# A change to a kernel

A Trainium2 kernel in Tile. Each change is traced through the code before it is run; then its result is given, and at the end why.

## The reference

~~~python
import math
import jax, jax.numpy as jnp
from jax import lax
import numpy as np
D_MODEL = 2048
BATCH = 1
SEQ = 512
DEPTH = 1
EPS = 1e-6
MLA_HEADS = 8
QK_NOPE_DIM = 128
QK_ROPE_DIM = 64
V_HEAD_DIM = 128
QK_HEAD_DIM = QK_NOPE_DIM + QK_ROPE_DIM
Q_LORA_RANK = 512
KV_LORA_RANK = 512
MLA_WIDTH = MLA_HEADS * V_HEAD_DIM
CONV_GROUPS = 8
CONV_GROUP_DIM = 128
CONV_WIDTH = CONV_GROUPS * CONV_GROUP_DIM
MIX_WIDTH = MLA_WIDTH + CONV_WIDTH
CONV_KERNEL = 3
ROPE_THETA = 10000.0
Q_BLOCK = 128
IN_SPLITS = (Q_LORA_RANK, KV_LORA_RANK, QK_ROPE_DIM, CONV_WIDTH, CONV_WIDTH, CONV_WIDTH)
IN_WIDTH = sum(IN_SPLITS)
D_FF = 5632
kernel_name = "hymba_mla_shortconv_convffn_encoder_block"
def rmsnorm(x, g):
    xf = x.astype(jnp.float32)
    y = xf * lax.rsqrt(jnp.mean(xf * xf, axis=-1, keepdims=True) + EPS)
    return (y * g.astype(jnp.float32)).astype(x.dtype)
def conv3_centred(h, w):
    hp = jnp.pad(h, ((0, 0), (1, 1), (0, 0)))
    return hp[:, :-2] * w[0] + hp[:, 1:-1] * w[1] + hp[:, 2:] * w[2]
def rope_tables(seq, dim, dtype):
    pos = jnp.arange(seq, dtype=jnp.float32)
    inv_freq = 1.0 / (ROPE_THETA ** (jnp.arange(0, dim, 2, dtype=jnp.float32) / dim))
    ang = pos[:, None] * inv_freq[None, :]
    return jnp.cos(ang).astype(dtype), jnp.sin(ang).astype(dtype)
def apply_rope(x, cos, sin):
    half = x.shape[-1] // 2
    x1, x2 = x[..., :half], x[..., half:]
    c = cos[None, :, None, :]
    s = sin[None, :, None, :]
    return jnp.concatenate([x1 * c - x2 * s, x1 * s + x2 * c], axis=-1)
def dense_bidirectional_attention(q, k, v):
    b, s, h, dqk = q.shape
    dv = v.shape[-1]
    nb = s // Q_BLOCK
    scale = 1.0 / math.sqrt(dqk)
    qb = q.reshape(b, nb, Q_BLOCK, h, dqk).transpose(1, 0, 2, 3, 4)
    def one_block(q_blk):
        scores = jnp.einsum('bqhd,bkhd->bhqk', q_blk, k).astype(jnp.float32) * scale
        probs = jax.nn.softmax(scores, axis=-1).astype(v.dtype)
        return jnp.einsum('bhqk,bkhd->bqhd', probs, v)
    out = lax.map(one_block, qb)
    return out.transpose(1, 0, 2, 3, 4).reshape(b, s, h, dv)
def setup_inputs(seed: int = 0) -> dict:
    key = jax.random.key(seed)
    ks = jax.random.split(key, 20)
    f32 = jnp.float32
    def w(k, shape, fan_in):
        return jax.random.normal(k, shape, f32) * (fan_in ** -0.5)
    def gain(k, shape):
        return 1.0 + 0.02 * jax.random.normal(k, shape, f32)
    L = DEPTH
    return {
        "x": jax.random.normal(ks[0], (BATCH, SEQ, D_MODEL), f32),
        "attn_norm_g": gain(ks[1], (L, D_MODEL)),
        "w_in": w(ks[2], (L, D_MODEL, IN_WIDTH), D_MODEL),
        "q_a_norm_g": gain(ks[3], (L, Q_LORA_RANK)),
        "kv_a_norm_g": gain(ks[4], (L, KV_LORA_RANK)),
        "w_q_b": w(ks[5], (L, Q_LORA_RANK, MLA_HEADS * QK_HEAD_DIM), Q_LORA_RANK),
        "w_kv_b": w(ks[6], (L, KV_LORA_RANK, MLA_HEADS * (QK_NOPE_DIM + V_HEAD_DIM)), KV_LORA_RANK),
        "sc_conv_w": w(ks[7], (L, CONV_KERNEL, CONV_WIDTH), CONV_KERNEL),
        "out_norm_attn_g": gain(ks[8], (L, MLA_WIDTH)),
        "out_norm_conv_g": gain(ks[9], (L, CONV_WIDTH)),
        "w_o": w(ks[10], (L, MIX_WIDTH, D_MODEL), MIX_WIDTH),
        "ffn_norm_g": gain(ks[11], (L, D_MODEL)),
        "w_ffn_up": w(ks[12], (L, D_MODEL, 2 * D_FF), D_MODEL),
        "ffn_conv_w": w(ks[13], (L, CONV_KERNEL, 2 * D_FF), CONV_KERNEL),
        "ffn_conv_b": 0.01 * jax.random.normal(ks[14], (L, 2 * D_FF), f32),
        "w_ffn_down": w(ks[15], (L, D_FF, D_MODEL), D_FF),
        "final_norm_g": gain(ks[16], (D_MODEL,)),
    }
def reference(x, attn_norm_g, w_in, q_a_norm_g, kv_a_norm_g, w_q_b, w_kv_b,
              sc_conv_w, out_norm_attn_g, out_norm_conv_g, w_o, ffn_norm_g,
              w_ffn_up, ffn_conv_w, ffn_conv_b, w_ffn_down, final_norm_g):
    b, s, _ = x.shape
    cos, sin = rope_tables(s, QK_ROPE_DIM, x.dtype)
    split_points = list(np.cumsum(IN_SPLITS)[:-1])
    for l in range(DEPTH):
        h = rmsnorm(x, attn_norm_g[l])
        z = h @ w_in[l]
        c_q, c_kv, k_rope, gate_b, gate_c, sc_h = jnp.split(z, split_points, axis=-1)
        q = (rmsnorm(c_q, q_a_norm_g[l]) @ w_q_b[l]).reshape(b, s, MLA_HEADS, QK_HEAD_DIM)
        q = jnp.concatenate([q[..., :QK_NOPE_DIM], apply_rope(q[..., QK_NOPE_DIM:], cos, sin)], axis=-1)
        kv = (rmsnorm(c_kv, kv_a_norm_g[l]) @ w_kv_b[l]).reshape(b, s, MLA_HEADS, QK_NOPE_DIM + V_HEAD_DIM)
        k_nope, v = kv[..., :QK_NOPE_DIM], kv[..., QK_NOPE_DIM:]
        k_pe = apply_rope(k_rope[:, :, None, :], cos, sin)
        k = jnp.concatenate([k_nope, jnp.broadcast_to(k_pe, (b, s, MLA_HEADS, QK_ROPE_DIM))], axis=-1)
        attn = dense_bidirectional_attention(q, k, v).reshape(b, s, MLA_WIDTH)
        y_conv = gate_b * conv3_centred(gate_c * sc_h, sc_conv_w[l])
        merged = jnp.concatenate([rmsnorm(attn, out_norm_attn_g[l]),
                                  rmsnorm(y_conv, out_norm_conv_g[l])], axis=-1)
        x = x + merged @ w_o[l]
        h = rmsnorm(x, ffn_norm_g[l])
        u = conv3_centred(h @ w_ffn_up[l], ffn_conv_w[l]) + ffn_conv_b[l]
        g, val = u[..., :D_FF], u[..., D_FF:]
        x = x + (jax.nn.silu(g) * val) @ w_ffn_down[l]
    return rmsnorm(x, final_norm_g)
_first_inputs = setup_inputs
def setup_inputs(seed=0):
    import zlib
    import numpy as np
    out = dict(_first_inputs(seed))
    spreads = {}
    factors = {'q_a_norm_g': 5.785,
     'kv_a_norm_g': 3.702,
     'out_norm_attn_g': 5.523,
     'out_norm_conv_g': 5.283,
     'ffn_norm_g': 5.075,
     'ffn_conv_b': 8.0,
     'final_norm_g': 2.907}
    for name, (base, spread) in spreads.items():
        noise = np.random.default_rng([zlib.crc32(name.encode()), seed]).standard_normal(out[name].shape)
        drawn = base * np.exp(spread * noise) if base else spread * noise
        out[name] = __import__('jax').numpy.asarray(drawn.astype(out[name].dtype))
    for name, factor in factors.items():
        out[name] = (out[name] * factor).astype(out[name].dtype)
    return out
_narrow_inputs = setup_inputs
def setup_inputs(seed=0):
    out = dict(_narrow_inputs(seed))
    wider = {'out_norm_attn_g': 3.41, 'out_norm_conv_g': 3.41, 'ffn_conv_b': 3.01, 'final_norm_g': 3.26}
    for name, times in wider.items():
        mean = out[name].mean()
        out[name] = (mean + times * (out[name] - mean)).astype(out[name].dtype)
    return out
_drawn_inputs = setup_inputs
def setup_inputs(seed=0):
    import zlib
    import numpy as np
    out = dict(_drawn_inputs(seed))
    spreads = {}
    factors = {}
    for name, (base, spread) in spreads.items():
        noise = np.random.default_rng([zlib.crc32(name.encode()), seed]).standard_normal(out[name].shape)
        drawn = base * np.exp(spread * noise) if base else spread * noise
        out[name] = __import__('jax').numpy.asarray(drawn.astype(out[name].dtype))
    for name, factor in factors.items():
        out[name] = (out[name] * factor).astype(out[name].dtype)
    return out
~~~

## The kernel

This version passes the check below. Parts that the changes do not touch are left out, as marked.

~~~python
from contextlib import ExitStack
import numpy as np
import concourse.bass as bass
import concourse.tile as tile
from concourse import bass_isa, mybir
from concourse._compat import with_exitstack
from concourse.masks import make_identity
F32 = mybir.dt.float32
F32R = mybir.dt.float32r
AF = mybir.ActivationFunctionType
ALU = mybir.AluOpType
P = 128
T = 512
TB = T // P
D = 2048
KD = D // P
H = 8
NOPE = 128
ROPE = 64
DV = 128
RANK = 512
KR = RANK // P
CW = 1024
KC = CW // P
FF = 5632
NF = FF // P
EPS = 1e-6
SCALE = float(1.0 / np.sqrt(np.float32(NOPE + ROPE)))
UW = 1024
NT = 80
NPLAIN = 4
AHEAD = 4
HT = T // 2
FILL = 3
WARM = 8
CHUNKS = [8, 8, 8, 8, 8, 4]
_VEC = {}
_n = 0
for _name, _w in (("q_g", KR), ("kv_g", KR), ("sc_w", 3 * KC), ("oa_g", KC), ("oc_g", KC),
                  ("ffn_g", KD), ("fin_g", KD), ("ff_w", 3 * 2 * NF), ("ff_b", 2 * NF)):
    _VEC[_name] = _n
    _n += _w
NVEC = _n
def unit_list():
    u = []
    u += [("lat", g, i) for g in range(2) for i in range(8)]
    u += [("kr",)]
    u += [("conv", i, s, j) for i in range(KC) for s in "chb" for j in range(2)]
    u += [("v", p) for p in range(H // 2)]
    u += [("qr", q) for q in range(H // 4)]
    u += [("qk", h) for h in range(H)]
    u += [("oa", n) for n in range(KD)]
    u += [("oc", n) for n in range(KD)]
    f0 = 0
    for c, w in enumerate(CHUNKS):
        for f in range(f0, f0 + w):
            for s in range(2):
                u += [("up", s, f, j) for j in range(2)]
        if c < len(CHUNKS) - 2:
            u += [("down", c, n) for n in range(KD)]
        f0 += w
    c = len(CHUNKS) - 2
    u += [("down", c, n) for n in range(KD)]
    u += [("last", n) for n in range(KD // 2)]
    return u
UNITS = unit_list()
UIDX = {k: i for i, k in enumerate(UNITS)}
def pack_weights(w_in, w_q_b, w_kv_b, w_o, w_up, w_down):
    wall = np.empty((len(UNITS), P, UW), np.float32)
    def kblock(w, k0, nk, cols):
        return w[k0 * P:(k0 + nk) * P][:, cols].reshape(nk, P, -1).transpose(1, 0, 2).reshape(P, -1)
    r0 = 2 * RANK
    z0 = r0 + ROPE
    conv0 = {"b": z0, "c": z0 + CW, "h": z0 + 2 * CW}
    qd = NOPE + ROPE
    starts = np.concatenate([[0], np.cumsum(CHUNKS)])
    for i, u in enumerate(UNITS):
        k = u[0]
        if k == "lat":
            wall[i] = kblock(w_in, 2 * u[2], 2, slice(u[1] * RANK, (u[1] + 1) * RANK))
        elif k == "kr":
            wall[i] = kblock(w_in, 0, KD, slice(r0, z0))
        elif k == "conv":
            c = conv0[u[2]] + u[1] * P
            wall[i] = kblock(w_in, 8 * u[3], 8, slice(c, c + P))
        elif k == "qr":
            for j in range(2):
                h = 4 * u[1] + 2 * j
                cols = np.concatenate([np.arange(h * qd + NOPE, (h + 1) * qd), np.arange((h + 1) * qd + NOPE, (h + 2) * qd)])
                wall[i][:, j * RANK:(j + 1) * RANK] = kblock(w_q_b, 0, KR, cols)
        elif k == "qk":
            h = u[1]
            wall[i][:, :RANK] = kblock(w_q_b, 0, KR, slice(h * qd, h * qd + NOPE))
            wall[i][:, RANK:] = kblock(w_kv_b, 0, KR, slice(h * (NOPE + DV), h * (NOPE + DV) + NOPE))
        elif k == "v":
            cols = np.concatenate([np.arange(h * (NOPE + DV) + NOPE, (h + 1) * (NOPE + DV)) for h in range(2 * u[1], 2 * u[1] + 2)])
            wall[i] = kblock(w_kv_b, 0, KR, cols)
        elif k == "oa":
            wall[i] = kblock(w_o, 0, 8, slice(u[1] * P, (u[1] + 1) * P))
        elif k == "oc":
            wall[i] = kblock(w_o, 8, 8, slice(u[1] * P, (u[1] + 1) * P))
        elif k == "up":
            c = u[1] * FF + u[2] * P
            wall[i] = w_up[:, c:c + P].reshape(8, 2, P, P)[:, u[3]].transpose(1, 0, 2).reshape(P, UW)
        elif k == "down":
            wall[i] = kblock(w_down, int(starts[u[1]]), 8, slice(u[2] * P, (u[2] + 1) * P))
        elif k == "last":
            for j in range(2):
                n = 2 * u[1] + j
                wall[i][:, j * RANK:(j + 1) * RANK] = kblock(w_down, int(starts[-2]), 4, slice(n * P, (n + 1) * P))
    return wall
class Item:
    def __init__(self, pe, key=None, part=slice(0, UW), posts=(), source=None):
        self.pe, self.key, self.part, self.posts, self.source = pe, key, part, list(posts), source
@with_exitstack
def encoder_block(ctx: ExitStack, tc: tile.TileContext, gx, wall, vecs, rot, out):
    nc = tc.nc
    cpool = ctx.enter_context(tc.tile_pool(name="cpool", bufs=1))
    tp = ctx.enter_context(tc.tile_pool(name="tp", bufs=NT))
    sp = ctx.enter_context(tc.tile_pool(name="sp", bufs=2))
    wraw = ctx.enter_context(tc.tile_pool(name="wraw", bufs=8))
    wsp = ctx.enter_context(tc.tile_pool(name="wsp", bufs=3))
    dram = ctx.enter_context(tc.tile_pool(name="dram", bufs=1, space=bass.MemoryType.DRAM))
    psum = ctx.enter_context(tc.tile_pool(name="psum", bufs=8, space=bass.MemoryType.PSUM))
    def tile_r():
        return tp.tile([P, T], F32R, tag="t", name="t")
    def pair():
        return tile_r(), tile_r()
    def ztile():
        return tp.tile([P, T], F32, tag="t", name="t")
    def ltile():
        return tp.tile([P, T], F32, tag="t", name="l")
    def ptile():
        return psum.tile([P, T], F32, tag="ps", name="ps")
    ones = cpool.tile([P, P], F32, name="ones")
    nc.gpsimd.memset(ones, 1.0)
    ident = cpool.tile([P, P], F32, name="ident")
    make_identity(nc, ident)
    first = cpool.tile([P, KD + T], F32, name="first")
    ga = first[:, :KD]
    vec = cpool.tile([P, NVEC], F32, name="vec")
    nvec = cpool.tile([P, 3 * NF], F32, name="nvec")
    cs = []
    warm = ptile()
    for _ in range(WARM):
        nc.tensor.matmul(warm[:, :P], lhsT=ones, rhs=ones, start=True, stop=True)
    def tables():
        nc.sync.dma_start(vec, vecs)
        taps = vec[:, _VEC["ff_w"]:_VEC["ff_b"]].rearrange("p (i f) -> p i f", i=3)[:, :, NF:]
        nc.vector.tensor_scalar(out=nvec.rearrange("p (i f) -> p i f", i=3), in0=taps, scalar1=-1.0, scalar2=None, op0=ALU.mult)
        for i in range(2):
            cs.append(ztile())
            nc.sync.dma_start(cs[i], rot[:, i, :])
    def x_dram(k):
        return gx[:, KD + k * T:KD + (k + 1) * T]
    def col(name, i):
        c = _VEC[name] + i
        return vec[:, c:c + 1]
    def tt(o, a, b, op, eng=None):
        (eng or nc.vector).tensor_tensor(out=o, in0=a, in1=b, op=op)
    def split(dst, src, eng=None):
        nc.scalar.copy(out=dst[0], in_=src)
        tt(dst[1], src, dst[0].bitcast(F32), ALU.subtract, eng)
    def split_scaled(dst, src, g):
        nc.scalar.activation(dst[0], src, AF.Copy, scale=g)
        nc.vector.scalar_tensor_tensor(out=dst[1], in0=src, scalar=g, in1=dst[0].bitcast(F32),
                                       op0=ALU.mult, op1=ALU.subtract)
    def mm(ps, w, x, start, stop):
        nc.tensor.matmul(ps, lhsT=w, rhs=x, start=start, stop=stop)
    def mm3(ps, w, s, x, start, stop, wide=slice(None)):
        mm(ps, w[0][:, s], x[0][:, wide], start, False)
        mm(ps, w[0][:, s], x[1][:, wide], False, False)
        mm(ps, w[1][:, s], x[0][:, wide], False, stop)
    def load_unit(key, part=slice(0, UW)):
        n = part.stop - part.start
        raw = wraw.tile([P, UW], F32, tag="raw", name="raw")[:, :n]
        if key == ("lat", 0, 0):
            for j in range(2):
                s = slice(j * RANK, (j + 1) * RANK)
                nc.sync.dma_start(raw[:, s], wall[UIDX[key], :, s])
        else:
            nc.sync.dma_start(raw, wall[UIDX[key], :, part])
        return raw
    def split_unit(key, part, raw):
        n = part.stop - part.start
        hi = wsp.tile([P, UW], F32R, tag="hi", name="hi")
        lo = wsp.tile([P, UW], F32R, tag="lo", name="lo")
        if key[0] == "kr":
            r = raw.rearrange("p (k c) -> p k c", c=ROPE)
            w = [z.rearrange("p (k c) -> p k c", c=P) for z in (hi, lo)]
            for j in range(2):
                split((w[j][:, :, :ROPE], w[j][:, :, ROPE:]), r[:, 8 * j:8 * j + 8, :])
            return w
        if key == ("lat", 0, 0):
            for j in range(2):
                s = slice(j * RANK, (j + 1) * RANK)
                if j:
                    x_in(1)
                split((hi[:, s], lo[:, s]), raw[:, s])
            return hi, lo
        split((hi[:, :n], lo[:, :n]), raw)
        return hi, lo
    def run(items, between):
        todo = [i for i, it in enumerate(items) if it.key is not None or it.source is not None]
        raws, ready, due = [], {}, {}
        loaded = nsplit = 0
        def load():
            nonlocal loaded
            if loaded < len(todo):
                it = items[todo[loaded]]
                raws.append(it.source[0]() if it.source else load_unit(it.key, it.part))
                for f in between.get(loaded, ()):
                    f()
                loaded += 1
        for _ in range(3):
            load()
        for i, it in enumerate(items):
            while raws and len(ready) < (3 if items[todo[nsplit]].source else 2):
                j = todo[nsplit]
                raw = raws.pop(0)
                ready[j] = items[j].source[1]() if items[j].source else split_unit(items[j].key, items[j].part, raw)
                nsplit += 1
                while loaded < min(len(todo), nsplit + (AHEAD if items[todo[min(loaded, len(todo) - 1)]].source else 3)):
# ... lines 224 to 235 left out
    items = []
    def add(pe, key=None, part=slice(0, UW), posts=()):
        it = Item(pe, key, part, posts)
        items.append(it)
        return it
    class Squares:
        def __init__(self, n=T):
            self.n, self.acc, self.more = n, None, []
        def add(self, src, eng=None):
            if self.acc is None:
                self.acc = ztile()[:, :self.n]
                nc.scalar.activation(self.acc, src, AF.Square)
                return
            sq = ztile()[:, :self.n]
            nc.scalar.activation(sq, src, AF.Square)
            tt(self.acc, self.acc, sq, ALU.add, eng)
        def add_late(self, src):
            sq = ztile()[:, :self.n]
            nc.scalar.activation(sq, src, AF.Square)
            self.more.append(sq)
    class Rstd:
        def __init__(self, sq, width, nb=TB):
            self.sq, self.width, self.nb = sq, width, nb
        def sums(self, _):
            self.ps = ptile()[:, :self.nb]
            parts = [self.sq.acc, *self.sq.more]
            for b in range(self.nb):
                for i, a in enumerate(parts):
                    mm(self.ps[:, b:b + 1], a[:, b * P:(b + 1) * P], ones[:, 0:1], i == 0, i == len(parts) - 1)
        def chain(self):
            nb = self.nb
            v = sp.tile([P, 5, TB], F32, tag="st", name="st")
# ... lines 268 to 277 left out
        def spread(self, _):
            self.ps2 = ptile()[:, :self.nb * P]
            mm(self.ps2, ones, self.dg, True, True)
        def take(self):
            self.r = ztile()[:, :self.nb * P]
            nc.scalar.copy(out=self.r, in_=self.ps2)
    def stats_sums(r):
        add(r.sums, posts=[(1, r.chain)])
    def stats_spread(r, posts=()):
        add(r.spread, posts=[(1, r.take), *posts])
    sq1 = Squares()
    h, xs = [], []
    def x_load(*ks):
        for k in ks:
            xs.append(ltile() if k else first[:, KD:])
            if k:
                nc.sync.dma_start(xs[k], x_dram(k))
            else:
                nc.sync.dma_start(first, gx[:, :KD + T])
# ... lines 297 to 309 left out
    def lat_pe(g, i):
        def pe(w):
            for kk in range(2):
                k = 2 * i + kk
                for j in range(KR):
                    if k == 0:
                        ps_lat[g, j] = ptile()
                    mm3(ps_lat[g, j], w, slice(kk * RANK + j * P, kk * RANK + (j + 1) * P), h[k], k == 0, k == KD - 1)
        return pe
    def lat_raw(g, js):
        for j in js:
            c = craw[g, j] = ztile()
            tt(c, ps_lat[g, j], r1.r, ALU.mult)
            sq_lat[g].add(c)
    def lat_norm(g, js):
        for j in js:
            c = craw[g, j]
            tt(c, c, rlat[g].r, ALU.mult)
            lat[g, j] = pair()
            split_scaled(lat[g, j], c, col("q_g" if g == 0 else "kv_g", j))
    lo64, hi64 = slice(0, ROPE), slice(ROPE, P)
    kr = {}
    def kr_pe(w):
        kr["ps"] = ptile()
        for k in range(KD):
            for e in range(2):
                mm(kr["ps"], w[k // 8][:, k % 8, :], h[k][e], k == 0 and e == 0, k == KD - 1 and e == 1)
# ... lines 337 to 345 left out
    def kr_sum():
        t = ztile()
        nc.scalar.copy(out=t[lo64, :], in_=kr["ps"][hi64, :])
        tt(t[lo64, :], kr["ps"][lo64, :], t[lo64, :], ALU.add)
        tt(t[lo64, :], t[lo64, :], r1.r[lo64, :], ALU.mult)
        kr["t"] = t
    def kr_rope():
        kr["q"] = rope(kr["t"][lo64, :], ROPE)
    def kr_split():
        kr["k"] = pair()
        split([z[lo64, :] for z in kr["k"]], kr["q"])
        for z in kr["k"]:
            nc.scalar.copy(out=z[hi64, :], in_=z[lo64, :].bitcast(F32))
    def conv3(o, p, w, bias=None):
        if bias is None:
            nc.scalar.activation(o, p, AF.Copy, scale=w[1])
        else:
            nc.scalar.activation(o, p, AF.Identity, bias=bias, scale=w[1])
        nc.vector.scalar_tensor_tensor(out=o[:, 1:], in0=p[:, :T - 1], scalar=w[0], in1=o[:, 1:], op0=ALU.mult, op1=ALU.add)
        nc.vector.scalar_tensor_tensor(out=o[:, :T - 1], in0=p[:, 1:], scalar=w[2], in1=o[:, :T - 1], op0=ALU.mult, op1=ALU.add)
    sq_y = Squares()
    ys = []
    def proj16(keys, act, posts, alternate=False):
        hold = {}
        def pe(j):
            def f(w):
                if j == 0:
                    hold["ps"] = ptile()
                for k in range(8):
                    a = act[2 * k + j if alternate else 8 * j + k]
                    mm3(hold["ps"], w, slice(k * P, (k + 1) * P), a, j == 0 and k == 0, j == 1 and k == 7)
            return f
        return [Item(pe(0), keys[0]), Item(pe(1), keys[1], posts=[(lag, lambda f=f: f(hold["ps"])) for lag, f in posts])]
# ... lines 379 to 381 left out
            def c(ps, z=z):
                z["c"] = ztile()
                tt(z["c"], ps, r1.r, ALU.mult)
            def hh(ps, z=z):
                z["h"] = ztile()
                tt(z["h"], ps, r1.r, ALU.mult)
                tt(z["h"], z["h"], z["c"], ALU.mult)
            def cv(ps, z=z, i=i):
                conv3(z["c"], z["h"], [col("sc_w", t * KC + i) for t in range(3)])
            def b(ps, z=z):
                y = ltile()
                tt(y, ps, r1.r, ALU.mult)
                tt(y, y, z["c"], ALU.mult)
                sq_y.add(y)
                ys.append(y)
# ... lines 397 to 399 left out
    def fill(n):
        for _ in range(n):
            it = next(conv, None)
            if it is not None:
                items.append(it)
    ats, sq_a = [], Squares()
    v, qr, qk, pr = {}, {}, {}, {}
    def values(p):
        W = 2 * DV
        pss = []
        def pe(w):
            for tb in range(TB):
                if tb % 2 == 0:
                    pss.append(ptile())
                o = pss[-1][:, (tb % 2) * W:(tb % 2 + 1) * W]
                for k in range(KR):
                    s = slice(k * W, (k + 1) * W)
                    a, b = (z[:, tb * P:(tb + 1) * P] for z in lat[1, k])
                    mm(o, a, w[0][:, s], k == 0, False)
                    mm(o, a, w[1][:, s], False, False)
                    mm(o, b, w[0][:, s], False, k == KR - 1)
        def post():
            for t2 in range(TB // 2):
                v[p, t2] = pair()
                split(v[p, t2], pss[t2])
        add(pe, ("v", p), posts=[(1, post)])
    def proj4(w, o, g):
        ps = ptile()
        for k in range(KR):
            mm3(ps, w, slice(o + k * P, o + (k + 1) * P), lat[g, k], k == 0, k == KR - 1)
        return ps
    def rope_queries(p):
        z = {}
        def pe(w):
            z["ps"] = proj4(w, 0, 0)
        def rotate():
            z["q"] = rope(z["ps"], P)
# ... lines 437 to 451 left out
        def pe(w):
            for g in range(2):
                z.append(proj4(w, g * RANK, g))
        def post():
            qk[hd] = pair(), pair()
            for g in range(2):
                split(qk[hd][g], z[g])
        add(pe, ("qk", hd), posts=[(1, post)])
    def scores(hd):
        z = {}
        ss = []
        def pe(_):
            ql, kl = qk[hd]
            for kb in range(TB):
                ps = ptile()
                s = slice(kb * P, (kb + 1) * P)
                mm3(ps, kl, s, ql, True, False)
                mm(ps, kr["k"][0][:, s], qr[hd], False, False)
                mm(ps, kr["k"][1][:, s], qr[hd], False, True)
                ss.append(ps)
# ... lines 472 to 478 left out
        def exps():
            z["e"] = [ztile() for _ in range(TB)]
            for kb in range(TB):
                tt(z["e"][kb], ss[kb], z["m"], ALU.subtract)
            for e in z["e"]:
                nc.scalar.activation(e, e, AF.Exp, scale=SCALE)
        def parts():
            for kb in range(TB):
                pr[hd, kb] = pair()
                split(pr[hd, kb], z["e"][kb])
            for kb in range(1, TB):
                tt(z["e"][0], z["e"][0], z["e"][kb], ALU.add, nc.gpsimd)
        def total():
            pr[hd, TB] = ztile()
            nc.gpsimd.partition_all_reduce(pr[hd, TB], z["e"][0], P, bass_isa.ReduceOp.add)
        add(pe, posts=[(1, maxima), (3, exps), (4, parts), (5, total)])
    def attend(hd):
        z = {}
        def pe(_):
            pv = z["pv"] = ptile()
            for kb in range(TB):
                o = (kb % 2) * 2 * DV + (hd % 2) * DV
                mm3(pv, v[hd // 2, kb // 2], slice(o, o + DV), pr[hd, kb], kb == 0, kb == TB - 1)
        def post():
            ri = ztile()
            nc.vector.reciprocal(ri, pr[hd, TB])
            a = ltile()
            tt(a, z["pv"], ri, ALU.mult)
            sq_a.add(a)
            ats.append(a)
        add(pe, posts=[(1, post)])
    x_load(0)
    x_in(0)
    for i in range(8):
# ... lines 513 to 515 left out
        if i == 6:
            stats_spread(r1)
    for i, ks in enumerate(((2, 3, 4), (5, 6, 7), (8, 9, 10), (11, 12, 13), (14, 15))):
        items[i].posts += [(0, lambda k=k: x_in(k)) for k in ks]
    for i in range(8):
        it = add(lat_pe(1, i), ("lat", 1, i))
# ... lines 522 to 539 left out
    for hd in range(H):
        if hd + 1 < H:
            queries_keys(hd + 1)
        fill(1)
        if hd % 2 == 0 and hd:
            values(hd // 2)
        if hd % 2 == 1 and hd + 1 < H:
            rope_queries(hd // 2 + 1)
        fill(FILL - 1 if hd + 1 < H else 4)
        attend(hd)
        if hd + 1 < H:
# ... lines 551 to 553 left out
    def split_all(dst, src, name, ks):
        for k in ks:
            dst.append(pair())
            split_scaled(dst[k], src[k], col(name, k))
    fill(2)
    stats_sums(ra)
    fill(1)
    stats_spread(ra, [(1 + k, lambda k=k: split_all(al, ats, "oa_g", [k])) for k in range(KC)])
    fill(6 * KC)
    def proj8(key, act, posts):
        z = {}
        def pe(w):
            z["ps"] = ptile()
            a = act()
            for k in range(8):
                mm3(z["ps"], w, slice(k * P, (k + 1) * P), a[k], k == 0, k == 7)
        add(pe, key, posts=[(lag, lambda f=f: f(z["ps"])) for lag, f in posts])
    xr, h2 = [], []
    for n in range(KD):
        def post(ps, n=n):
            x, t = ztile(), ztile()
            nc.sync.dma_start(x, x_dram(n))
            tt(t, ps, ra.r, ALU.mult)
            xr.append(ltile())
            tt(xr[n], x, t, ALU.add)
        proj8(("oa", n), lambda: al, [(1, post)])
        if n == 2:
            stats_sums(rc)
        if n == 4:
            stats_spread(rc, [(1 + k, lambda k=k: split_all(yl, ys, "oc_g", [k])) for k in range(KC)])
    for n in range(KD):
        def post(ps, n=n):
            t = ztile()
            tt(t, ps, rc.r, ALU.mult)
            tt(xr[n], xr[n], t, ALU.add)
            rx.sq.add(xr[n])
            h2.append(pair())
            split_scaled(h2[n], xr[n], col("ffn_g", n))
            save(("xr", n), [xr[n]])
        proj8(("oc", n), lambda: yl, [(1, post)])
    def half(t, i):
        return t[:, i * HT:(i + 1) * HT]
    saved = {}
    def save(name, src):
        saved[name] = [(dram.tile([P, T], F32, name=f"{name[0]}{name[1]}_{i}"), t.dtype) for i, t in enumerate(src)]
        for (o, _), t in zip(saved[name], src):
            nc.gpsimd.dma_start(o, t.bitcast(F32))
    def restore(name):
        ts = [tp.tile([P, T], dt, tag="t", name="t") for _, dt in saved[name]]
        for o, (d, _) in zip(ts, saved[name]):
            nc.sync.dma_start(o.bitcast(F32), d)
        return ts
    def conv_up(u, t, s, f):
        c = s * NF + f
        taps = [nvec[:, i * NF + f:i * NF + f + 1] for i in range(3)] if s else [col("ff_w", i * 2 * NF + c) for i in range(3)]
        conv3(u, t, taps, col("ff_b", c))
        if s == 0:
            nc.scalar.activation(u, u, AF.Silu)
    def gated(us, f):
        tt(us[1], us[0], us[1], ALU.mult)
        a = pair()
        split(a, us[1])
        save(("act", f), a)
    def up_plain(f, by_half):
        us, its = [None, None], []
        for s in range(2):
            def conv(ps, s=s):
                t = ztile()
                us[s] = ztile()
                if s == 0:
                    tt(t, ps, rx.r, ALU.mult)
                else:
                    nc.vector.scalar_tensor_tensor(out=t, in0=ps, scalar=-1.0, in1=rx.r, op0=ALU.mult, op1=ALU.mult)
                conv_up(us[s], t, s, f)
            lag = 5 if (f, s) == (0, 0) else 1
            its.append(proj16([("up", s, f, j) for j in range(2)], h2, [(lag, conv)] + [(lag + 1, lambda ps: gated(us, f))] * s, True))
        return its
    operands = []
    def make_operands(i):
        (a,), (b,) = restore(("xr", 2 * i)), restore(("xr", 2 * i + 1))
        for k, t in ((2 * i, a), (2 * i + 1, b)):
            nc.vector.scalar_tensor_tensor(out=t, in0=t, scalar=col("ffn_g", k), in1=rx.r, op0=ALU.mult, op1=ALU.mult)
        u, v = ztile(), ztile()
        tt(half(u, 0), half(a, 0), half(a, 1), ALU.subtract)
        tt(half(u, 1), half(b, 1), half(a, 1), ALU.subtract)
        nc.vector.scalar_tensor_tensor(out=half(v, 0), in0=half(a, 0), scalar=-1.0, in1=half(u, 1), op0=ALU.mult, op1=ALU.subtract)
        nc.vector.scalar_tensor_tensor(out=half(v, 1), in0=half(v, 0), scalar=-1.0, in1=half(b, 0), op0=ALU.mult, op1=ALU.subtract)
        one = tile_r()
        split((half(one, 0), half(one, 1)), half(a, 0))
        got = {1: (half(one, 0), half(one, 1))}
        for src, names in ((u, (5, 7)), (v, (6, 4)), (b, (2, 3))):
            p = pair()
            split(p, src)
            for j, q in enumerate(names):
                got[q] = half(p[0], j), half(p[1], j)
        operands.append(got)
    banks = []
    def mark():
        for _ in range(2):
            banks.append(ptile()[:, :HT])
            mm(banks[-1], h2[0][0][:, :P], h2[0][0][:, :HT], True, True)
    def product(ps, w, q, start):
        n = len(operands)
        for k in range(n):
            for i, (a, b) in enumerate(((0, 0), (0, 1), (1, 0))):
                nc.tensor.matmul(ps, lhsT=w[a][:, k * P:(k + 1) * P], rhs=operands[k][q][b], start=start and k == 0 and i == 0,
                                 stop=k == n - 1 and i == 2, skip_group_check=True)
    def seven(index, units, posts):
        z, raw = {}, {}
        bank = index % 2
        def load(*names):
            def f():
                for a in names:
                    raw[a] = load_unit(units[a])
            return f
        def parts(src):
            hi = wsp.tile([P, UW], F32R, tag="hi", name="hi")
            lo = wsp.tile([P, UW], F32R, tag="lo", name="lo")
            split((hi, lo), src)
            return hi, lo
        def first():
            raw["s"] = wraw.tile([P, UW], F32, tag="raw", name="raw")
            tt(raw["s"], raw["a11"], raw["a21"], ALU.add)
            nc.gpsimd.dma_start(raw["a21"], wall[UIDX[units["a22"]]], accum_op=ALU.add)
            return parts(raw["a11"])
        def plus(name):
            def f():
                tt(raw["s"], raw["s"], raw[name], ALU.add)
                return parts(raw["s"])
            return f
        def bank_of(name, new):
            if new:
                z[name] = ptile()[:, :HT]
            return z[name]
        def pe(name, q, start):
            def f(w):
                if name == "h":
                    z["h"] = banks[bank]
                product(bank_of(name, start), w, q, start)
            return f
        def seed():
            z["h"] = banks[bank]
            nc.scalar.copy(out=z["h"], in_=z["f"])
        def keep(name, src):
            def f():
                z[name] = ztile()[:, :HT]
                nc.scalar.copy(out=z[name], in_=z[src])
            return f
        def call(name, *args):
            return lambda: posts[name](*(z[a] for a in args))
        order = (("f", 1, True, load("a11", "a21"), first, [(1, seed)]),
                 ("g", 7, True, load("a22"), lambda: parts(raw["s"]), [(1, keep("s7", "g"))]),
                 ("h", 6, False, load("a12"), plus("a22"), [(1, keep("u2", "h"))]),
                 ("f", 2, False, load(), lambda: parts(raw["a12"]), [(1, call("c11", "f"))]),
                 ("h", 5, False, load(), lambda: parts(raw["a21"]), [(1, call("c22", "h", "s7"))]),
                 ("g", 4, False, load(), lambda: parts(raw["a22"]), [(1, call("c21", "g", "u2"))]),
                 ("h", 3, False, load(), plus("a12"), [(1, call("c12", "h"))]))
        return [Item(pe(b, q, start), posts=after, source=(before, make)) for b, q, start, before, make, after in order]
    def up_seven(f):
        tg, tv, us = [], [], [None, None]
        def c11(ps):
            tg.append(ztile())
            nc.scalar.copy(out=half(tg[0], 0), in_=ps)
        def c22(ps, other):
            tv.append(ztile())
            tt(half(tv[0], 1), ps, other, ALU.add)
        def c21(ps, other):
            tt(half(tv[0], 0), ps, other, ALU.add)
            us[1] = ztile()
            conv_up(us[1], tv[0], 1, f)
        def c12(ps):
            nc.scalar.copy(out=half(tg[0], 1), in_=ps)
            us[0] = ztile()
            conv_up(us[0], tg[0], 0, f)
        units = {f"a{s + 1}{j + 1}": ("up", s, f, j) for s in range(2) for j in range(2)}
        its = seven(f, units, {"c11": c11, "c22": c22, "c21": c21, "c12": c12})
        its[-1].posts.append((2, lambda: gated(us, f)))
        return its
    starts = [sum(CHUNKS[:i]) for i in range(len(CHUNKS))]
    last = len(CHUNKS) - 1
    plain = []
    for f in range(0, NPLAIN - 2):
        plain += [it for its in up_plain(f, False) for it in its]
    four = [it for f in range(NPLAIN - 2, NPLAIN) for it in up_plain(f, True)]
    plain += [its[j] for j in range(2) for its in four]
    plain.insert(2, Item(rx.sums, posts=[(1, rx.chain)]))
    plain.insert(4, Item(rx.spread, posts=[(1, rx.take)]))
    for i in range(KD // 2):
        plain[(6, 7, 8, 9, 10, 14, 15, 16)[i]].posts.append((0, lambda i=i: make_operands(i)))
    plain[-2].posts.append((0, mark))
    items.extend(plain)
    for f in range(NPLAIN, NF):
        items.extend(up_seven(f))
    acts = {}
    def fetch(fs):
        for f in fs:
            acts[f] = restore(("act", f))
    def down(c):
        for n in range(KD):
            proj8(("down", c, n), lambda: [acts[starts[c] + k] for k in range(8)],
                  [(1, lambda ps, n=n: tt(xr[n], ps, xr[n], ALU.add))])
    def fetch_xr(ns):
        for n in ns:
            (xr[n],) = restore(("xr", n))
    at = len(items) - 7
    items[at].posts.append((0, lambda: fetch(range(0, 2))))
    items[at + 4].posts.append((0, lambda: fetch(range(2, 6))))
    items[at + 5].posts.append((0, lambda: fetch(range(6, 8))))
    items[at + 5].posts.append((0, lambda: fetch_xr(range(4))))
    items[at + 6].posts.append((0, lambda: fetch_xr(range(4, KD))))
    for c in range(last):
        at = len(items)
        down(c)
        for f in range(CHUNKS[c + 1]):
            items[at + f].posts.append((0, lambda f=f, c=c: fetch([starts[c + 1] + f])))
    wl = []
    def last_weights(n):
        raw = load_unit(("last", n))
        for j in range(2):
            wl.append(pair())
            split(wl[-1], raw[:, j * RANK:(j + 1) * RANK])
    for n in range(KD // 2):
        items[-2 * (KD // 2 - n)].posts.append((0, lambda n=n: last_weights(n)))
    norms = []
    def last_half(half):
        tk = slice(half * HT, (half + 1) * HT)
        rz = Rstd(Squares(HT), D, HT // P)
        scaled, sums = [], []
        def store(i, r):
            o = scaled[i]
            tt(o, o, r.unsqueeze(1).broadcast_to([P, 2, HT]), ALU.mult)
            nc.sync.dma_start(out[:, 2 * i:2 * i + 2, tk], o)
        for n in range(KD):
            def pe(_, n=n):
                sums.append(ptile()[:, :HT])
                for k in range(4):
                    mm3(sums[n], wl[n], slice(k * P, (k + 1) * P), acts[starts[last] + k], k == 0, k == 3, tk)
            def post(n=n):
                x = xr[n][:, tk]
                tt(x, sums[n], x, ALU.add)
                if n < KD - 1:
                    rz.sq.add(x)
                else:
                    rz.sq.add_late(x)
            def scale(n=n):
                if n % 2 == 0:
                    scaled.append(ztile().rearrange("p (n t) -> p n t", n=2))
                nc.scalar.activation(scaled[n // 2][:, n % 2, :], xr[n][:, tk], AF.Copy, scale=col("fin_g", n))
            add(pe, posts=[(1, post), (2, scale)])
            if half == 1 and n == 2:
                stats_sums(norms[0][0])
            if half == 1 and n == 5:
                stats_spread(norms[0][0], [(1 + i, lambda i=i, z=norms[0]: z[1](i, z[0].r)) for i in range(KD // 2)])
        norms.append((rz, store))
    last_half(0)
    last_half(1)
    rz, store = norms[1]
    stats_sums(rz)
    add(rz.spread, posts=[(1, lambda i=i: store(i, rz.ps2)) for i in range(KD // 2)])
    run(items, {0: [lambda: x_load(1)], 1: [lambda: x_load(2, 3)], 2: [lambda: x_load(*range(4, 8))],
                3: [lambda: x_load(*range(8, 12))], 4: [lambda: x_load(*range(12, KD))], 7: [tables]})
def _rotary():
    inv = np.float32(1.0) / np.power(np.float32(10000.0), np.arange(0, ROPE, 2, dtype=np.float32) / np.float32(ROPE))
    ang = np.arange(T, dtype=np.float32)[None, :] * inv.astype(np.float32)[:, None]
    c, s = np.cos(ang).astype(np.float32), np.sin(ang).astype(np.float32)
    return np.ascontiguousarray(np.stack([np.concatenate([c, c, c, c]), np.concatenate([-s, s, -s, s])], axis=1))
def kernel(x, attn_norm_g, w_in, q_a_norm_g, kv_a_norm_g, w_q_b, w_kv_b, sc_conv_w, out_norm_attn_g, out_norm_conv_g,
           w_o, ffn_norm_g, w_ffn_up, ffn_conv_w, ffn_conv_b, w_ffn_down, final_norm_g):
    import concourse.bacc as bacc
    from concourse.bass_utils import run_bass_kernel_spmd
    a = {k: np.asarray(v) for k, v in locals().items() if k not in ("bacc", "run_bass_kernel_spmd")}
    def cols(v):
        return np.asarray(v).reshape(-1, P).T
    arrays = {
        "gx": np.ascontiguousarray(np.concatenate(
            [cols(a["attn_norm_g"]), a["x"][0].T.reshape(KD, P, T).transpose(1, 0, 2).reshape(P, KD * T)], axis=1)),
        "wall": pack_weights(a["w_in"][0], a["w_q_b"][0], a["w_kv_b"][0], a["w_o"][0], a["w_ffn_up"][0], a["w_ffn_down"][0]),
        "vecs": np.ascontiguousarray(np.concatenate([
            cols(a["q_a_norm_g"]), cols(a["kv_a_norm_g"]), cols(a["sc_conv_w"]),
# ... lines 833 to 835 left out
    }
    nc = bacc.Bacc("TRN2", target_bir_lowering=False, num_devices=1, dynamic_dma_scratch_size=1024)
    aps = [nc.dram_tensor(k, v.shape, mybir.dt.from_np(v.dtype), kind="ExternalInput").ap() for k, v in arrays.items()]
    aps.append(nc.dram_tensor("out", (P, KD, T), F32, kind="ExternalOutput").ap())
    with tile.TileContext(nc, schedule_with_timeline_sim=True) as tc:
        encoder_block(tc, *aps)
    r = run_bass_kernel_spmd(nc, [arrays], core_ids=[0])
    o = np.asarray(r.results[0]["out"])
    return np.ascontiguousarray(o.transpose(1, 0, 2).reshape(D, T).T)[None]
~~~

## The check

Each version is built for the chip and then run in the instruction-level simulator with its race detector on. The run must end, and the outputs must be finite and agree with the reference within bounds. A version can fail by a data race, a semaphore race, a deadlock, NaN or inf, wrong values, a read of memory that it has not written, or a refusal by the build. The simulator fills memory that was never written with NaN and refuses most reads of bytes that still belong to an earlier tile. Tile gives a tile its slot at its first write; tiles of one tag take their slots in the order in which the code first writes them, while other ready work may be reordered; a deadlock over slots is found when the kernel is built.

## Change 1, to the kernel above

~~~diff
--- before.py
+++ after.py
@@ -56,11 +56,8 @@
         for f in range(f0, f0 + w):
             for s in range(2):
                 u += [("up", s, f, j) for j in range(2)]
-        if c < len(CHUNKS) - 2:
-            u += [("down", c, n) for n in range(KD)]
         f0 += w
-    c = len(CHUNKS) - 2
-    u += [("down", c, n) for n in range(KD)]
+    u += [("ds", c, m, i, j) for c in range(len(CHUNKS) - 1) for m in range(KD // 4) for i in range(2) for j in range(2)]
     u += [("last", n) for n in range(KD // 2)]
     return u
 UNITS = unit_list()
@@ -102,8 +99,9 @@
         elif k == "up":
             c = u[1] * FF + u[2] * P
             wall[i] = w_up[:, c:c + P].reshape(8, 2, P, P)[:, u[3]].transpose(1, 0, 2).reshape(P, UW)
-        elif k == "down":
-            wall[i] = kblock(w_down, int(starts[u[1]]), 8, slice(u[2] * P, (u[2] + 1) * P))
+        elif k == "ds":
+            w = w_down[8 * P * u[1]:8 * P * (u[1] + 1)].reshape(4, 2, P, 4, 2, 2, P)[:, u[4], :, u[2], :, u[3]]
+            wall[i] = w.transpose(1, 2, 0, 3).reshape(P, UW)
         elif k == "last":
             for j in range(2):
                 n = 2 * u[1] + j
@@ -611,6 +609,9 @@
             nc.scalar.activation(u, u, AF.Silu)
     def gated(us, f):
         tt(us[1], us[0], us[1], ALU.mult)
+        if f < starts[last]:
+            save(("act", f), [us[1]])
+            return
         a = pair()
         split(a, us[1])
         save(("act", f), a)
@@ -629,10 +630,12 @@
             its.append(proj16([("up", s, f, j) for j in range(2)], h2, [(lag, conv)] + [(lag + 1, lambda ps: gated(us, f))] * s, True))
         return its
     operands = []
-    def make_operands(i):
+    def normed_operands(i):
         (a,), (b,) = restore(("xr", 2 * i)), restore(("xr", 2 * i + 1))
         for k, t in ((2 * i, a), (2 * i + 1, b)):
             nc.vector.scalar_tensor_tensor(out=t, in0=t, scalar=col("ffn_g", k), in1=rx.r, op0=ALU.mult, op1=ALU.mult)
+        operands.append(make_operands(a, b))
+    def make_operands(a, b):
         u, v = ztile(), ztile()
         tt(half(u, 0), half(a, 0), half(a, 1), ALU.subtract)
         tt(half(u, 1), half(b, 1), half(a, 1), ALU.subtract)
@@ -646,19 +649,21 @@
             split(p, src)
             for j, q in enumerate(names):
                 got[q] = half(p[0], j), half(p[1], j)
-        operands.append(got)
+        return got
     banks = []
     def mark():
         for _ in range(2):
-            banks.append(ptile()[:, :HT])
-            mm(banks[-1], h2[0][0][:, :P], h2[0][0][:, :HT], True, True)
-    def product(ps, w, q, start):
-        n = len(operands)
-        for k in range(n):
-            for i, (a, b) in enumerate(((0, 0), (0, 1), (1, 0))):
-                nc.tensor.matmul(ps, lhsT=w[a][:, k * P:(k + 1) * P], rhs=operands[k][q][b], start=start and k == 0 and i == 0,
-                                 stop=k == n - 1 and i == 2, skip_group_check=True)
-    def seven(index, units, posts):
+            banks.append(ptile())
+            mm(banks[-1], h2[0][0][:, :P], h2[0][0], True, True)
+    def product(ps, w, q, start, ops):
+        n = len(ops)
+        for e in range(UW // P // n):
+            for k in range(n):
+                c = (e * n + k) * P
+                for i, (a, b) in enumerate(((0, 0), (0, 1), (1, 0))):
+                    nc.tensor.matmul(half(ps, e), lhsT=w[a][:, c:c + P], rhs=ops[k][q][b], start=start and k == 0 and i == 0,
+                                     stop=k == n - 1 and i == 2, skip_group_check=True)
+    def seven(index, units, posts, ops, wide=HT, lean=False):
         z, raw = {}, {}
         bank = index % 2
         def load(*names):
@@ -676,6 +681,11 @@
             tt(raw["s"], raw["a11"], raw["a21"], ALU.add)
             nc.gpsimd.dma_start(raw["a21"], wall[UIDX[units["a22"]]], accum_op=ALU.add)
             return parts(raw["a11"])
+        def a12():
+            w = parts(raw["a12"])
+            if lean:
+                nc.gpsimd.dma_start(raw["s"], wall[UIDX[units["a12"]]], accum_op=ALU.add)
+            return w
         def plus(name):
             def f():
                 tt(raw["s"], raw["s"], raw[name], ALU.add)
@@ -683,16 +693,14 @@
             return f
         def bank_of(name, new):
             if new:
-                z[name] = ptile()[:, :HT]
+                z[name] = ptile()[:, :wide]
             return z[name]
         def pe(name, q, start):
             def f(w):
-                if name == "h":
-                    z["h"] = banks[bank]
-                product(bank_of(name, start), w, q, start)
+                product(bank_of(name, start), w, q, start, ops)
             return f
         def seed():
-            z["h"] = banks[bank]
+            z["h"] = banks[bank][:, :wide]
             nc.scalar.copy(out=z["h"], in_=z["f"])
         def keep(name, src):
             def f():
@@ -701,13 +709,14 @@
             return f
         def call(name, *args):
             return lambda: posts[name](*(z[a] for a in args))
+        kept, kept2 = [() if a in posts else (a,) for a in ("s7", "u2")]
         order = (("f", 1, True, load("a11", "a21"), first, [(1, seed)]),
-                 ("g", 7, True, load("a22"), lambda: parts(raw["s"]), [(1, keep("s7", "g"))]),
-                 ("h", 6, False, load("a12"), plus("a22"), [(1, keep("u2", "h"))]),
-                 ("f", 2, False, load(), lambda: parts(raw["a12"]), [(1, call("c11", "f"))]),
-                 ("h", 5, False, load(), lambda: parts(raw["a21"]), [(1, call("c22", "h", "s7"))]),
-                 ("g", 4, False, load(), lambda: parts(raw["a22"]), [(1, call("c21", "g", "u2"))]),
-                 ("h", 3, False, load(), plus("a12"), [(1, call("c12", "h"))]))
+                 ("g", 7, True, load("a22"), lambda: parts(raw["s"]), [(1, call("s7", "g") if "s7" in posts else keep("s7", "g"))]),
+                 ("h", 6, False, load("a12"), plus("a22"), [(1, call("u2", "h") if "u2" in posts else keep("u2", "h"))]),
+                 ("f", 2, False, load(), a12, [(1, call("c11", "f"))]),
+                 ("h", 5, False, load(), lambda: parts(raw["a21"]), [(1, call("c22", "h", *kept))]),
+                 ("g", 4, False, load(), lambda: parts(raw["a22"]), [(1, call("c21", "g", *kept2))]),
+                 ("h", 3, False, load(), (lambda: parts(raw["s"])) if lean else plus("a12"), [(1, call("c12", "h"))]))
         return [Item(pe(b, q, start), posts=after, source=(before, make)) for b, q, start, before, make, after in order]
     def up_seven(f):
         tg, tv, us = [], [], [None, None]
@@ -726,7 +735,7 @@
             us[0] = ztile()
             conv_up(us[0], tg[0], 0, f)
         units = {f"a{s + 1}{j + 1}": ("up", s, f, j) for s in range(2) for j in range(2)}
-        its = seven(f, units, {"c11": c11, "c22": c22, "c21": c21, "c12": c12})
+        its = seven(f, units, {"c11": c11, "c22": c22, "c21": c21, "c12": c12}, operands)
         its[-1].posts.append((2, lambda: gated(us, f)))
         return its
     starts = [sum(CHUNKS[:i]) for i in range(len(CHUNKS))]
@@ -739,33 +748,47 @@
     plain.insert(2, Item(rx.sums, posts=[(1, rx.chain)]))
     plain.insert(4, Item(rx.spread, posts=[(1, rx.take)]))
     for i in range(KD // 2):
-        plain[(6, 7, 8, 9, 10, 14, 15, 16)[i]].posts.append((0, lambda i=i: make_operands(i)))
+        plain[(6, 7, 8, 9, 10, 14, 15, 16)[i]].posts.append((0, lambda i=i: normed_operands(i)))
     plain[-2].posts.append((0, mark))
     items.extend(plain)
     for f in range(NPLAIN, NF):
         items.extend(up_seven(f))
-    acts = {}
-    def fetch(fs):
-        for f in fs:
-            acts[f] = restore(("act", f))
-    def down(c):
-        for n in range(KD):
-            proj8(("down", c, n), lambda: [acts[starts[c] + k] for k in range(8)],
-                  [(1, lambda ps, n=n: tt(xr[n], ps, xr[n], ALU.add))])
-    def fetch_xr(ns):
-        for n in ns:
-            (xr[n],) = restore(("xr", n))
+    acts, xt, sums = {}, {}, {}
+    def part_of(n, h):
+        return half(xt[n // 4, n % 2, h], n % 4 // 2)
+    def fetch_xr(m):
+        for a in range(2):
+            for h in range(2):
+                xt[m, a, h] = ztile()
+                for e in range(2):
+                    nc.sync.dma_start(half(xt[m, a, h], e), half(saved[("xr", 4 * m + 2 * e + a)][0][0], h))
+    def sums_of(c, i):
+        (a,), (b,) = (restore(("act", starts[c] + 2 * i + j)) for j in range(2))
+        sums.setdefault(c, []).append(make_operands(a, b))
+    def down_seven(c, m):
+        def onto(a, h, op):
+            def f(ps):
+                tt(xt[m, a, h], xt[m, a, h], ps, op)
+            return f
+        units = {f"a{i + 1}{j + 1}": ("ds", c, m, i, j) for i in range(2) for j in range(2)}
+        posts = {"s7": onto(1, 1, ALU.subtract), "u2": onto(1, 0, ALU.subtract), "c11": onto(0, 0, ALU.add),
+                 "c22": onto(1, 1, ALU.subtract), "c21": onto(1, 0, ALU.subtract), "c12": onto(0, 1, ALU.add)}
+        return seven(m, units, posts, sums.setdefault(c, []), T, True)
     at = len(items) - 7
-    items[at].posts.append((0, lambda: fetch(range(0, 2))))
-    items[at + 4].posts.append((0, lambda: fetch(range(2, 6))))
-    items[at + 5].posts.append((0, lambda: fetch(range(6, 8))))
-    items[at + 5].posts.append((0, lambda: fetch_xr(range(4))))
-    items[at + 6].posts.append((0, lambda: fetch_xr(range(4, KD))))
+    for i, j in enumerate((0, 2, 4, 5)):
+        items[at + j].posts.append((0, lambda i=i: sums_of(0, i)))
+    for m in range(KD // 4):
+        items[at + (5, 6, 6, 6)[m]].posts.append((0, lambda m=m: fetch_xr(m)))
     for c in range(last):
-        at = len(items)
-        down(c)
-        for f in range(CHUNKS[c + 1]):
-            items[at + f].posts.append((0, lambda f=f, c=c: fetch([starts[c + 1] + f])))
+        for m in range(KD // 4):
+            its = down_seven(c, m)
+            if c + 1 < last:
+                its[2].posts.append((0, lambda c=c, m=m: sums_of(c + 1, m)))
+            items.extend(its)
+    def fetch(f):
+        acts[f] = restore(("act", f))
+    for i in range(4):
+        items[-25 + 2 * i].posts.append((0, lambda i=i: fetch(starts[last] + i)))
     wl = []
     def last_weights(n):
         raw = load_unit(("last", n))
@@ -773,24 +796,24 @@
             wl.append(pair())
             split(wl[-1], raw[:, j * RANK:(j + 1) * RANK])
     for n in range(KD // 2):
-        items[-2 * (KD // 2 - n)].posts.append((0, lambda n=n: last_weights(n)))
+        items[-1 if n == KD // 2 - 1 else -15 + 2 * n].posts.append((0, lambda n=n: last_weights(n)))
     norms = []
-    def last_half(half):
-        tk = slice(half * HT, (half + 1) * HT)
+    def last_half(hf):
+        tk = slice(hf * HT, (hf + 1) * HT)
         rz = Rstd(Squares(HT), D, HT // P)
-        scaled, sums = [], []
+        scaled, out_ps = [], []
         def store(i, r):
             o = scaled[i]
             tt(o, o, r.unsqueeze(1).broadcast_to([P, 2, HT]), ALU.mult)
             nc.sync.dma_start(out[:, 2 * i:2 * i + 2, tk], o)
         for n in range(KD):
             def pe(_, n=n):
-                sums.append(ptile()[:, :HT])
+                out_ps.append(ptile()[:, :HT])
                 for k in range(4):
-                    mm3(sums[n], wl[n], slice(k * P, (k + 1) * P), acts[starts[last] + k], k == 0, k == 3, tk)
+                    mm3(out_ps[n], wl[n], slice(k * P, (k + 1) * P), acts[starts[last] + k], k == 0, k == 3, tk)
             def post(n=n):
-                x = xr[n][:, tk]
-                tt(x, sums[n], x, ALU.add)
+                x = part_of(n, hf)
+                tt(x, out_ps[n], x, ALU.add)
                 if n < KD - 1:
                     rz.sq.add(x)
                 else:
@@ -798,11 +821,11 @@
             def scale(n=n):
                 if n % 2 == 0:
                     scaled.append(ztile().rearrange("p (n t) -> p n t", n=2))
-                nc.scalar.activation(scaled[n // 2][:, n % 2, :], xr[n][:, tk], AF.Copy, scale=col("fin_g", n))
+                nc.scalar.activation(scaled[n // 2][:, n % 2, :], part_of(n, hf), AF.Copy, scale=col("fin_g", n))
             add(pe, posts=[(1, post), (2, scale)])
-            if half == 1 and n == 2:
+            if hf == 1 and n == 2:
                 stats_sums(norms[0][0])
-            if half == 1 and n == 5:
+            if hf == 1 and n == 5:
                 stats_spread(norms[0][0], [(1 + i, lambda i=i, z=norms[0]: z[1](i, z[0].r)) for i in range(KD // 2)])
         norms.append((rz, store))
     last_half(0)
~~~

### Trace

1. Hunks in order.
   - `unit_list`: the "down" units become `("ds", c, m, i, j)`, which is 5·4·2·2 = 80 units.
   - `pack_weights`: a new `ds` packing, `(P, 2, 4, P)` flattened to 1024 columns.
   - `gated`: for `f < starts[last]`, one F32 tile is saved instead of a pair.
   - `make_operands` is split into `normed_operands` and a function that returns `got`.
   - `mark`: the two persistent PSUM banks are marked over all 512 columns.
   - `product`: takes `ops`, and gains an `e` loop over `half(ps, e)`.
   - `seven`: gains `wide` and `lean`, a DMA accumulate onto `raw["s"]`, and optional `s7`/`u2` posts. `pe` no longer sets `z["h"]`.
   - Down phase: `xt` tiles, `sums_of` and `down_seven` replace `down`.
   - `fetch` and `last_weights` move to new items. `last_half` reads through `part_of`.

2. Packing. `reshape(4, 2, P, 4, 2, 2, P)[:, u[4], :, u[2], :, u[3]]` has row index k, j, p and column index m, e, i, p. The result is `(4, P, 2, P)`, and `transpose(1, 2, 0, 3)` gives partition, e, k, column. `product` reads `c = (e * n + k) * P` with n = 4: first trip 0, middle trip (e=1, k=0) 512, last trip 896. The output block is 4m + 2e + i. `part_of(n, h)` uses `xt[n // 4, n % 2, h]` and half `n % 4 // 2`, the same mapping. For n = 7 this is m=1, a=1, e=1, and `fetch_xr` fills it from `4 * m + 2 * e + a` = 7. Indices agree.

3. Operands. `sums_of(c, i)` restores acts 8c+2i and 8c+2i+1, matching row blocks 2k and 2k+1. `gated` saved them as a single tile, so `(a,)` unpacks. The list from `sums.setdefault(c, [])` is passed by reference. Chunk 0 gets four entries from posts at `at + 0, 2, 4, 5`. Chunk c+1 gets four from `its[2]` of m = 0..3. Every list has 4 entries before its first `pe`, and `len(ops)` is taken when `pe` executes. Acts 40..43 still save pairs, which `fetch` restores for `mm3`. Closed.

4. Signs. The up path treats its second row as negated: `scalar=-1.0` in `up_plain` and negated taps in `nvec`. There, c22 is `h + s7` and c21 is `g + u2`, both negative. The down path subtracts s7 and h from `xt[m, 1, 1]`, and u2 and g from `xt[m, 1, 0]`; c11 and c12 are added. The algebra agrees if each PSUM accumulator holds what the up path's holds.

5. Is `z["h"]` set before the item-2 `pe`? Its `pe` now calls `bank_of("h", False)`. `seed` is item 0's lag-1 post, and part of `run` is left out. `seed` also supplies the data that item 2 accumulates onto, so it already has to be traced before item 2 in the passing version. This settles the name as well. The marked width is now 512 (`mm(banks[-1], h2[0][0][:, :P], h2[0][0], True, True)`), so the bits under both halves of `h` start set.

6. `lean`: `a12()` accumulates a12 into `raw["s"]` after `plus("a22")` has changed it and `parts` has read it. Item 6 then takes `parts(raw["s"])`. Tile tracks these reads and writes. The DMA is issued from GpSimd, the engine the Trainium skill's DMA page requires for accumulation. Closed.

7. Slots of tag "t", NT = 80. One operand set is 2 + 3·2 = 8 halves-tiles at most; `one` is a single tile, so it is 1 + 6 = 7. At the end of the down phase: xt 16, chunk-4 operands 4·7 = 28, acts 8, and `wl` 4 per call. Calls n = 0..6 give 28, and 16+28+8+28 = 80. The last call follows the last down `pe`, after which the operands can be released. In mid-phase, 16 + 28 + 28 + 4 temporaries = 76. At the junction, 56 up operands shrink as q1, q5/q7 and q4/q6 finish while the new sets arrive. No cycle is found.

8. PSUM written-bits in `product`. The flag is `start=start and k == 0 and i == 0`, with no term in `e`. Does the second half start again in the same bank? For down, n = 4, so `range(UW // P // n)` is e = 0, 1, and `ps` is a 512-column tile, exactly one 2 KiB bank. With start True (items "f", 1 and "g", 7):
   - e=0, k=0, i=0: start clears the bank's bits, then writes columns 0..255. The next 11 matmuls accumulate there and leave those bits set.
   - e=1, k=0, i=0: start is True again. The Trainium skill's PSUM page says a first matmul clears the bits of the whole 2 KiB bank on the quadrants it writes, not only its own columns. Columns 0..255 keep their data but lose their bits; columns 256..511 are then written.

9. Does anything accumulate later into columns 0..255? Yes: `("f", 2, False, ...)` and `("g", 4, False, ...)`. At item 3, e=0, k=0, i=0 has start False on clear bits, so it overwrites. The first product in those columns is lost, and the next 11 matmuls add to the new value. `call("c11", "f")` therefore adds only product 2 for e=0, while e=1 holds product 1 plus product 2. `g` likewise loses product 7 in e=0 before `c21`. `seed` and `s7` read their snapshots earlier, when the data are still intact, so `h` is right.

10. Does a group check stop it? `skip_group_check=True` remains on each of these matmuls. The PSUM page says such clearing raises no error and gives wrong numbers. The passing `values` also starts twice per bank, but each half there is complete and never receives a later accumulation, so it is not a counterexample. The up path has n = 8 and e = 0 only, so it is unaffected.

11. Remaining places. `onto` reads a single PSUM input on VectorE, which is legal. `fetch_xr` fills both halves of each `xt` tile. `last_half` no longer shadows `half`. The values lost in step 9 are finite, so no NaN arises from them.

12. Forecast: the certain fault is the repeated start in `product`. It hits blocks 4m and 4m+1 (e=0) in every chunk that `down_seven` handles: c11 loses a whole product for first-half tokens of block 4m, and c21 does for block 4m+1. Large parts of the FFN result are missing, and the final norm spreads this over the first-half tokens. No earlier build or slot failure was found, so finite wrong values come first.

Verdict before the run: it gives wrong values (chance of passing: 7 in 100).

### Result

The version gave wrong values.

~~~text
output 0 (1, 512, 2048): relative error 4.706e-01 (under 2e-2 is asked for); farthest at (0, 108, 731): -10.318103790283203 for 5.295783042907715
~~~

## Trying a fix

Steps 8 and 9 found this: the repeated start in `product`. Column 731 is block 5, so m = 1, a = 1, e = 0; token 108 lies in h = 0. That is `c21`, which lost product 7. A repair must start each bank once, before either half accumulates.

~~~diff
--- before.py
+++ after.py
@@ -662,5 +662,5 @@
                 c = (e * n + k) * P
                 for i, (a, b) in enumerate(((0, 0), (0, 1), (1, 0))):
-                    nc.tensor.matmul(half(ps, e), lhsT=w[a][:, c:c + P], rhs=ops[k][q][b], start=start and k == 0 and i == 0,
+                    nc.tensor.matmul(half(ps, e), lhsT=w[a][:, c:c + P], rhs=ops[k][q][b], start=start and e == 0 and k == 0 and i == 0,
                                      stop=k == n - 1 and i == 2, skip_group_check=True)
     def seven(index, units, posts, ops, wide=HT, lean=False):
~~~

The one start clears the bits of the bank; the e = 1 half then overwrites on clear bits and accumulates, so both halves keep products 1 and 7 for items 3 and 5. It relies on TensorE issuing e = 0 first, as written. No tile or slot changes, and the up path has only e = 0. The remaining risk is a second numerical fault hidden under the large error; the indices and signs agree, so a pass is likely. Chance of passing: 90 in 100.

The patched version passed the check.

The run confirms that one start per starting product in the shared bank removes the error; the patched version was not run on a chip. The patch cures the fault, adds no order and gives up nothing of the change. `values` and `Rstd.sums` also start several times in a bank, but each range is complete before the next start, so neither needs mending. The single start is not the only possible repair, as the try's word "must" suggests: on trn2, zeroing the bank from VectorE before the product and starting no matmul in it would also give the right sums, because adding onto zero and overwriting agree.

## Why change 1 failed

The Trainium skill's PSUM page states the deciding rule: a starting matmul clears the written-bits of its whole 2 KiB bank, on the quadrants it writes, and leaves the data. The earlier `product` was safe, because n was 8 and the tile was 256 columns wide, so a starting product started its bank once. The page reports such clearing measured on trn2 silently giving wrong sums, so a chip would be expected to give wrong values too (not run).

The trace in hindsight. The forecast was right. Steps 8 and 9 decided it: the first ran e = 0 and e = 1 with the missing e term, and the second followed the cleared bits to the later products. Step 12 placed the damage correctly. Steps 3, 5 and 7 lean on the left-out part of `run` for when posts execute. The patched version, which differs only in `start`, settles the doubts on slots, on the packing and signs, and on the accumulate in `lean`, as far as the simulator and the check's bounds go.

To carry over. When several column ranges share one PSUM bank, check at each start that no other range already written there, on the quadrants that the start clears, is still to be accumulated onto. With `skip_group_check=True` on its matmuls, as here, a range whose bits an earlier start left clear needs no start of its own, because its first matmul overwrites.
